# Token mixing, routed mixture of experts and a final normalisation

A Trainium2 kernel in raw Bass, and a series of changes to it. Each change is traced through the code, then its result is given.

Phase one walks four prompt groups of 512 tokens and a 32-token sample group. It stores `h` and `hn` rows to DRAM, and its gpsimd queue scatters token ids into `slot_dram`. Phase three loops over 16 experts and their 128-row blocks: gpsimd gathers rows of `hn_dram`, the tensor engine multiplies operands split into high and low parts, and the scalar engine stores each block's result to `y_dram` while handling the next block. Phase four gathers two expert rows per token, the vector engine adds them to `h` with gains and normalises, and the scalar queue stores the output. Each engine has its own queue, and counting semaphores order work between queues and between dependent instructions of one queue.

## The inputs

The reference program's inputs, by name, type and shape:

~~~text
x_prompt: float32 [1, 2048, 1024]
x_sample: float32 [1, 32, 1024]
state_pool: float32 [1, 1, 15, 512]
g_mix: float32 [1, 1024]
w_in: float32 [1, 1024, 3584]
w_pool: float32 [1, 4, 128, 128]
pool_scale: float32 [1, 512]
g_v: float32 [1, 512]
w_spatial: float32 [1, 4, 128, 128]
b_spatial: float32 [1, 4, 128]
w_up_pool: float32 [1, 512, 1024]
w_up_gmlp: float32 [1, 512, 1024]
w_out: float32 [1, 1024, 1024]
g_ffn: float32 [1, 1024]
w_group: float32 [1, 1024, 4]
b_group: float32 [1, 4]
w_router: float32 [1, 1024, 16]
b_router: float32 [1, 16]
w_gate: float32 [1, 16, 1024, 512]
w_up: float32 [1, 16, 1024, 512]
w_down: float32 [1, 16, 512, 1024]
g_final: float32 [1024]
~~~

## The kernel

This version passes the check below. Parts that the changes do not touch are left out, as marked.

~~~python
from contextlib import ExitStack
import concourse.bass as bass
from concourse import mybir
F32 = mybir.dt.float32
F32R = mybir.dt.float32r
BF16 = mybir.dt.bfloat16
I32 = mybir.dt.int32
U32 = mybir.dt.uint32
ALU = mybir.AluOpType
ACT = mybir.ActivationFunctionType
AX = mybir.AxisListType.X
P = 128
D = 1024
KD = D // P
SEQ = 2048
SAMPLE = 32
HALF = 512
KH = HALF // P
IN_COLS = 3 * HALF + 2 * D
HIST = 15
GROUP = 512
TPG = GROUP // P
NPROMPT = SEQ // GROUP
NT = SEQ // P + 1
NG, EPG = 4, 4
NE = NG * EPG
BPE = (SEQ + SAMPLE + P - 1) // P
NSLOT = NE * BPE
MAXBLK = (2 * (SEQ + SAMPLE)) // P + NE + 1
EPS = 1e-6
NREC = 10
NEG = -3.0e38
NPAN = 22
PRE = 4
SPLITS = 20
# ... lines 36 to 43 left out
def bank_uses(nt, nt_next, first):
    seq = []
    if not first:
        seq += [("u", m) for m in range(4)]
        for i in range(4):
            seq += [("ga", 2 * i), ("ga", 2 * i + 1), ("gb", 2 * i), ("gb", 2 * i + 1)]
            seq += [("P", 2 * i), ("Q", 2 * i), ("P", 2 * i + 1), ("Q", 2 * i + 1)]
    seq += [("x", t, c) for t in range(nt_next) for c in range(2)]
    if not first:
        seq += [("hn", t, c) for t in range(nt) for c in range(2)]
    if nt_next:
        seq += [("a", 0), ("a", 1), ("a", 2), ("pm", 0), ("a", 3), ("pm", 1)]
        seq += [("sp", t) for t in range(nt_next)]
        seq += [("pm", 2), ("pm", 3)]
    return {key: i for i, key in enumerate(seq)}, len(seq)
PRO_USES, N_PRO = bank_uses(0, TPG, True)
MID_USES, N_MID = bank_uses(TPG, TPG, False)
LAST_P_USES, N_LAST_P = bank_uses(TPG, 1, False)
SAM_USES, N_SAM = bank_uses(1, 0, False)
assert N_PRO % 2 == N_MID % 2 == 0
N_USES = N_PRO + (NPROMPT - 1) * N_MID + N_LAST_P + N_SAM
def wait_apart(eng, s, value, passed):
    eng.wait_ge(s, value)
    eng.sem_inc(passed, 1)
class PhaseOne:
    def __init__(self, g):
        self.g = g
        static = isinstance(g, int)
        self.pro = static and g < 0
        self.nt = 0 if self.pro else (1 if static and g == NPROMPT else TPG)
        self.n = SAMPLE if static and g == NPROMPT else GROUP
        self.rows = SAMPLE if static and g == NPROMPT else P
        self.next = not (static and g == NPROMPT)
        self.nt2 = 0 if not self.next else (1 if static and g == NPROMPT - 1 else TPG)
        self.n2 = SAMPLE if static and g == NPROMPT - 1 else GROUP
        self.rows2 = SAMPLE if static and g == NPROMPT - 1 else P
        before_last = N_PRO + (NPROMPT - 1) * N_MID
        if self.pro:
            self.uses, self.start = PRO_USES, 0
        elif static and g == NPROMPT:
            self.uses, self.start = SAM_USES, before_last + N_LAST_P
        elif static and g == NPROMPT - 1:
            self.uses, self.start = LAST_P_USES, before_last
        else:
            self.uses, self.start = MID_USES, (N_PRO + g * N_MID if static else None)
        self.before = None if self.pro else (
            (LAST_P_USES, N_LAST_P) if static and g == NPROMPT else (MID_USES, N_MID))
# ... lines 91 to 103 left out
def build(nc, x_prompt, x_sample, state_pool, g_mix, w_in, w_pool, pool_scale, g_v, w_spatial, b_spatial,
# ... lines 105 to 107 left out
    def sem(name):
        return outer.enter_context(nc.semaphore(name))
    def tiles(stack):
        def sb(name, shape, dt=F32):
            return stack.enter_context(nc.sbuf_tensor(name, shape, dt))
        return sb
    h_dram = nc.dram_tensor("h_rows", [SEQ + SAMPLE, D], F32).ap()
    hn_dram = nc.dram_tensor("hn_rows", [SEQ + SAMPLE, D], F32).ap()
    slot_dram = nc.dram_tensor("slot_ids", [P * NSLOT, 1], I32).ap()
    y_dram = nc.dram_tensor("expert_rows", [(MAXBLK + 1) * P, D], F32).ap()
    with outer:
        keep = tiles(outer)
        ident = keep("ident", [P, P])
        records = keep("records", [P, NT, NREC])
# ... lines 122 to 127 left out
        psum = [outer.enter_context(nc.psum_tensor(f"bank{b}", [P, 512], F32)) for b in range(8)]
# ... lines 129 to 132 left out
def phase_one(nc, v):
# ... lines 134 to 143 left out
    with stack:
# ... lines 145 to 159 left out
        S = sb("S", [P, 4, GROUP])
# ... lines 161 to 202 left out
        zero_i = S[:, 2, 0:NSLOT].bitcast(I32)
        histT = xb[0:16, :, 0:HALF]
        low7 = sb("low7", [P, 2, TPG], I32)
        high7 = sb("high7", [P, 2, TPG], I32)
        const_in, const_tr, const_ok, setup, dve_setup = (sem(s) for s in (
            "const_in", "const_tr", "const_ok", "setup", "dve_setup"))
        passed_pool, passed_dve = sem("passed_pool"), sem("passed_dve")
        raw_in = [sem("raw_in0"), sem("raw_in1")]
        w_hi, w_lo, half_used = sem("w_hi"), sem("w_lo"), sem("half_used")
        a_full = [sem("a0_full"), sem("a1_full")]
        a_free = [sem("a0_free"), sem("a1_free")]
        x_in = [sem("x_in0"), sem("x_in1")]
        x_ss, x_ms, x_rs, x_scaled, xT_hi = (sem(s) for s in ("x_ss", "x_ms", "x_rs", "x_scaled", "xT_hi"))
# ... lines 216 to 257 left out
        def x_rows(ph, t, nxt=True):
            g = ph.g + 1 if nxt else ph.g
            if isinstance(g, int) and g == NPROMPT:
                return x_sample[0, :, :]
            return x_prompt[0, bass.ds(g * GROUP + t * P, P), :]
        def passes(eng, body):
            body(PhaseOne(-1))
            with eng.Fori(0, NPROMPT - 1) as g:
                body(PhaseOne(g))
            body(PhaseOne(NPROMPT - 1))
            body(PhaseOne(NPROMPT))
        def wait(eng, s, value):
            if not (isinstance(value, int) and value <= 0):
                eng.wait_ge(s, value)
        def full(eng, ph, *key):
            b, q = ph.use(*key)
            eng.wait_ge(a_full[b], q + 1)
            return b
        def freed(eng, ph, *key):
            b, q = ph.use(*key)
            eng.wait_ge(a_free[b], q + 1)
        def panel_done(eng, ph, i):
            if ph.pro:
                i += 18
# ... lines 282 to 287 left out
            elif i in (14, 16, 18):
                eng.wait_ge(half_used, 3 * ph.g + 2 + (i - 14) // 2)
                return
            elif i in (15, 17):
                eng.wait_ge(o_full, ph.g * 2 * TPG + (1 if i == 15 else 2) * ph.nt)
                return
            elif i == 19:
                eng.wait_ge(v_full, (ph.g + 1) * TPG + ph.nt2)
                return
            else:
                b, q = ph.use("a", 2 * (i - 20) + 1)
            eng.wait_ge(a_full[b], q + 1)
        block_stack = ExitStack()
        block = block_stack.enter_context(nc.Block())
        @block.sync
        def _(sp):
            consts = [
                (wp_raw, v["w_pool"][0].rearrange("g c d -> c g d")),
                (wsp_raw, v["w_spatial"][0].rearrange("h i j -> i h j")),
                (bsp[:, :, :].rearrange("p h i -> p (h i)"),
                 v["b_spatial"].rearrange("a h i -> a (h i)").broadcast_to([P, HALF])),
                (gv[:, :], v["g_v"].broadcast_to([P, HALF])),
                (gmix_col[:, :], v["g_mix"][0].rearrange("(k p) -> p k", p=P)),
                (gffn_col[:, :], v["g_ffn"][0].rearrange("(k p) -> p k", p=P)),
                (pscale[:, :], v["pool_scale"][0].rearrange("(k p) -> p k", p=P)),
                (wr[:, :, 0:4], v["w_group"][0].rearrange("(k p) n -> p k n", p=P)),
                (wr[:, :, 4:20], v["w_router"][0].rearrange("(k p) n -> p k n", p=P)),
                (br[:, 0:4], v["b_group"].broadcast_to([P, NG])),
                (br[:, 4:20], v["b_router"].broadcast_to([P, NE])),
            ]
            assert len(consts) == 11
            sp.wait_ge(setup, 1)
            sp.dma_start(state[1:16, :], v["state_pool"][0, 0, :, :]).then_inc(const_in, 16)
            with nc.allow_non_contiguous_dma(reason="short columns of constants"):
                for dst, src in consts:
                    sp.dma_start(dst, src).then_inc(const_in, 16)
            def load_panel(ph, i):
                par, n = ph.panel(i)
                if not (ph.pro and i < 2):
                    sp.wait_ge(w_lo, n - 1)
                for view, src in panel_sources(i, ph.pro):
                    sp.dma_start(view(raw[par]), src).then_inc(raw_in[par], 16)
            def store_h(ph, tiles):
                for t in tiles:
                    sp.wait_ge(hn_ok, ph.g * TPG + t + 1)
                    rows = bass.ds(ph.g * GROUP + t * P, ph.rows)
                    sp.dma_start(h_dram[rows, :], h[0:ph.rows, t, :]).then_inc(h_out, 16)
                    sp.dma_start(hn_dram[rows, :], hn[0:ph.rows, t % 2, :]).then_inc(hn_out[t % 2], 16)
            def body(ph):
                count = PRE if ph.pro else (NPAN if ph.next else NPAN - PRE)
                for i in range(count):
                    load_panel(ph, i)
                    if not ph.pro and i == 15:
                        panel_done(sp, ph, 13)
                        for t in range(ph.nt):
                            sp.dma_start(h[0:ph.rows, t, :], x_rows(ph, t, False)).then_inc(res_in, 16)
                    if not ph.pro and i == 19:
                        store_h(ph, range(0, ph.nt - 2))
                    if not ph.pro and i == 20:
                        store_h(ph, range(ph.nt - 2, ph.nt))
                if not ph.next:
                    store_h(ph, range(ph.nt))
                if isinstance(ph.g, int) and ph.g == NPROMPT - 1:
                    sp.wait_ge(vf_ok, NT)
                    sp.dma_start(v["new_v"][0, 0, :, :], vf[0:SAMPLE, :]).then_inc(v_out, 16)
            passes(sp, body)
            sp.wait_ge(v_out, 16)
            sp.wait_ge(h_out, 16 * NT)
            sp.wait_ge(hn_out[0], 16 + 16 * (2 * NPROMPT + 1))
            sp.wait_ge(hn_out[1], 16 + 16 * 2 * NPROMPT)
            for c, out in ((0, v["new_pool_prompt"]), (1, v["new_pool_sample"])):
                sp.wait_ge(hist_ok, c + 1)
                sp.dma_start(out[0, 0, :, :], histT[1:16, c, :]).then_inc(hist_out, 16)
            sp.wait_ge(hist_out, 32)
        @block.gpsimd
        def _(pool):
            nc.gpsimd.memset(state, 0.0).then_inc(setup, 1)
            nc.gpsimd.memset(half_neg[:, :], -0.5).then_inc(setup, 1)
            nc.gpsimd.memset(ones[:, :], 1.0).then_inc(setup, 1)
            nc.gpsimd.memset(zero_i, 0).then_inc(setup, 1)
            nc.gpsimd.iota(iota16[:, :], pattern=[[1, NE]], base=0, channel_multiplier=0,
                           allow_small_or_imprecise_dtypes=True).then_inc(setup, 1)
            nc.gpsimd.iota(tok_all[:, :], pattern=[[P, NT]], base=0, channel_multiplier=1).then_inc(setup, 1)
            nc.gpsimd.memset(lg[:, :, 4:8], NEG).then_inc(hn_out[0], 16)
            nc.gpsimd.memset(records[:, :, :], 0.0).then_inc(hn_out[1], 16)
            nc.gpsimd.memset(running[:, :], 0.0).then_inc(setup, 1)
            pool.wait_ge(setup, 7)
            nc.gpsimd.affine_select(out=ident[:, :], in_=ones[:, :], compare_op=ALU.is_equal, fill=0.0, base=0,
                                    pattern=[[-1, P]], channel_multiplier=1).then_inc(setup, 1)
            nc.gpsimd.affine_select(out=upper[:, :], in_=ones[:, :], compare_op=ALU.is_gt, fill=0.0, base=0,
                                    pattern=[[1, P]], channel_multiplier=-1).then_inc(setup, 1)
            pool.wait_ge(const_in, 16 * 12)
            nc.gpsimd.affine_select(out=wsp_raw, in_=wsp_raw, compare_op=ALU.is_ge, fill=0.0, base=0,
                                    pattern=[[0, 4], [-1, P]], channel_multiplier=1).then_inc(setup, 1)
            pool.dma_start(slot_dram.rearrange("(p n) o -> p (n o)", p=P), zero_i).then_inc(scattered, 16)
            def rsqrt(ms_sem, value, rows, col, done):
                pool.wait_ge(ms_sem, value)
                nc.gpsimd.tensor_tensor(rs[0:rows, col:col + 1], ms[0:rows, col:col + 1], half_neg[0:rows, :],
                                        ALU.pow).then_inc(done, 1)
            def body(ph):
                first = (ph.g + 1) * TPG
                for t in range(ph.nt2):
                    if t >= 2 or not ph.pro:
                        pool.wait_ge(xT_hi, 2 * (first + t - 1))
                    pool.dma_start(xb[0:ph.rows2, t % 2, :], x_rows(ph, t)).then_inc(x_in[t % 2], 16)
                    if t:
                        rsqrt(x_ms, first + t, ph.rows2, (t - 1) % 2, x_rs)
                if ph.nt2:
                    rsqrt(x_ms, first + ph.nt2, ph.rows2, (ph.nt2 - 1) % 2, x_rs)
                for t in range(ph.nt):
                    rsqrt(h_ms, ph.g * TPG + t + 1, ph.rows, 8 + t, h_rs)
                for t in range(ph.nt2):
                    rsqrt(v_ms, first + t + 1, ph.rows2, 4 + t, v_rs)
                if ph.nt:
                    pool.wait_ge(dest_ok, ph.g + 1)
                    wait_apart(pool, scattered, 16 + 32 * TPG * ph.g, passed_pool)
                    for t in range(ph.nt):
                        for c in range(2):
                            nc.gpsimd.indirect_dma_start(
                                out=slot_dram,
                                out_offset=bass.IndirectOffsetOnAxis(ap=dest[0:ph.rows, c, t:t + 1], axis=0),
                                in_=tok[0:ph.rows, t:t + 1], in_offset=None).then_inc(scattered, 16)
            passes(pool, body)
            pool.wait_ge(scattered, 16 + 32 * NT)
        @block.scalar
        def _(act):
            act.wait_ge(const_in, 16 * 12)
            act.wait_ge(setup, 10)
            nc.scalar.activation(wp[0][:, :, :], wp_raw, ACT.Copy).then_inc(const_ok, 1)
            act.wait_ge(const_tr, 1)
# ... lines 418 to 429 left out
            def body(ph):
# ... lines 431 to 473 left out
                if not ph.pro:
                    if not ph.next:
                        split(ph, 16)
                    split(ph, 17)
                    if ph.next:
                        split(ph, 18)
                    for t in range(ph.nt):
                        act.wait_ge(h_part, g * 2 * TPG + ph.nt + t + 1)
                        if t:
                            act.wait_ge(h_ss, g * TPG + t)
                        nc.scalar.activation(junk[0:ph.rows, :], h[0:ph.rows, t, :], ACT.Square,
                                             accum_out=ss[0:ph.rows, 8 + t:9 + t]).then_inc(h_ss, 1)
                    if ph.next:
                        split(ph, 19)
                if ph.next:
                    split(ph, o + 2)
# ... lines 490 to 531 left out
        def _(dve):
            tt, ts, stt = nc.vector.tensor_tensor, nc.vector.tensor_scalar, nc.vector.scalar_tensor_tensor
            lo = lambda out, x, hi: tt(out, x, hi.bitcast(F32), ALU.subtract)
            dve.wait_ge(setup, 10)
            for m in range(4):
                ts(corr[:, m, :], iota16[:, :], 1.0, float(2 << m), ALU.add, ALU.min)
# ... lines 538 to 544 left out
            for k in range(KD):
                ts(wr[:, k, :], wr[:, k, :], gffn_col[:, k:k + 1], None, ALU.mult)
            dve.wait_ge(scattered, 16)
            dve.wait_ge(const_ok, 1)
            lo(wp[1][:, :, :], wp_raw, wp[0][:, :, :])
# ... lines 550 to 553 left out
            def split(ph, i):
                par, n = ph.panel(i)
                dve.wait_ge(w_hi, n + 1)
                for view, k in panel_scales(i, ph.pro):
                    if k is None:
                        last = lo(view(wl[par]), view(raw[par]), view(wh[par]))
                    else:
                        last = stt(view(wl[par]), view(raw[par]), gmix_col[:, k:k + 1], view(wh[par]).bitcast(F32),
                                   ALU.mult, ALU.subtract)
                last.then_inc(w_lo, 1)
            def mean(ss_sem, value, rows, col, width, done):
                dve.wait_ge(ss_sem, value)
                ts(ms[0:rows, col:col + 1], ss[0:rows, col:col + 1], 1.0 / width, EPS, ALU.mult, ALU.add)\
                    .then_inc(done, 1)
            def rows_of_x(ph, t):
                r, num = ph.rows2, (ph.g + 1) * TPG + t
                mean(x_ss, num + 1, r, t % 2, D, x_ms)
                dve.wait_ge(x_rs, num + 1)
                ts(xb[0:r, t % 2, :], xb[0:r, t % 2, :], rs[0:r, t % 2:t % 2 + 1], None, ALU.mult).then_inc(x_scaled, 1)
                for c in range(2):
                    b = full(dve, ph, "x", t, c)
# ... lines 575 to 611 left out
            def pooled(ph, m):
# ... lines 613 to 624 left out
                d = win[(m + 1) % 2][:, 0:n2]
                stt(d, src[:, 16:end], 1.0 / (2 << m), ext[:, 16:end], ALU.mult, ALU.subtract).then_inc(d_ok, 1)
                dve.wait_ge(d_hi, (ph.g + 1) * 4 + m + 1)
                lo(dd[1][:, m % 2, 0:n2], d, dd[0][:, m % 2, 0:n2]).then_inc(d_lo, 1)
            def pa_low(ph, m):
                b = full(dve, ph, "pm", m)
                dve.wait_ge(pa_hi, (ph.g + 1) * 4 + m + 1)
                stt(pa[1][:, m, 0:ph.n2], bankA[b][:, 0:ph.n2], pscale[:, m:m + 1], pa[0][:, m, 0:ph.n2].bitcast(F32),
                    ALU.mult, ALU.subtract).then_inc(a_free[b], 1)
            def spatial(ph, t):
                r = ph.rows2
# ... lines 636 to 680 left out
            def place(ph):
# ... lines 682 to 701 left out
                if isinstance(g, int):
                    nc.vector.tensor_copy(records[0:r, g * TPG:g * TPG + nt, :], rec[0:r, 0:nt, :])
                else:
                    nc.vector.tensor_copy(records[0:r, bass.ds(g * TPG, TPG), :], rec[0:r, :, :])
                dve.drain()
                stt(dest_f[0:r, :, 0:nt], low7[0:r, :, 0:nt], float(NSLOT), high7[0:r, :, 0:nt], ALU.mult, ALU.add)
                wait_apart(dve, scattered, 16 + 32 * TPG * g, passed_dve)
                dve.drain()
                which = slice(g * TPG, g * TPG + nt) if isinstance(g, int) else bass.ds(g * TPG, TPG)
                nc.vector.tensor_copy(tok[:, 0:nt], tok_all[:, which])
                for c in range(2):
                    last = stt(dest[0:r, c, 0:nt], rec[0:r, 0:nt, 2 + c], float(BPE), dest_f[0:r, c, 0:nt],
                               ALU.mult, ALU.add)
                last.then_inc(dest_ok, 1)
            def body(ph):
# ... lines 717 to 720 left out
                else:
                    for i in range(2):
                        split(ph, i + 1)
                        for m in (2 * i, 2 * i + 1):
                            b = full(dve, ph, "u", m)
                            t1 = win[m % 2][:, 0:n]
                            tt(t1, bankA[b][:, 0:n], S[:, m, 0:n], ALU.mult).then_inc(a_free[b], 1)
                            dve.wait_ge(pb_hi, g * 4 + m + 1)
                            lo(pb[1][:, m, 0:n], t1, pb[0][:, m, 0:n]).then_inc(pb_ok, 1)
                    for i in range(4):
# ... lines 731 to 733 left out
                        for c in range(2):
                            m = 2 * i + c
                            for kind, (gate, name) in enumerate((("ga", "P"), ("gb", "Q"))):
                                freed(dve, ph, gate, m)
                                b = full(dve, ph, name, m)
                                part = S[:, 2 * kind + c, 0:n]
                                tt(part, bankA[b][:, 0:n], part, ALU.mult).then_inc(a_free[b], 1)
                            dve.drain()
                            t1 = win[m % 2][:, 0:n]
# ... lines 743 to 965 left out
def phase_three(nc, v):
# ... lines 967 to 973 left out
    with stack:
# ... lines 975 to 979 left out
        x = sb("x_rows", [P, D])
        xT = [sb("ex_hi", [P, KD, P], F32R), sb("ex_lo", [P, KD, P], F32R)]
        sg = sb("sg", [P, HALF])
        hid = sb("hid", [P, HALF])
        hT = [sb("hT_hi", [P, KH, P], F32R), sb("hT_lo", [P, KH, P], F32R)]
        y = sb("y_rows", [P, D])
        blank = sb("blank", [P, D])
        slots = sb("slots", [P, NSLOT], I32)
        idx = sb("idx", [P, 1], I32)
        blk_f = sb("blk_f", [P, NE])
        blk_i = sb("blk_i", [P, NE], I32)
        sums = [sb("sums0", [P, NE]), sb("sums1", [P, NE])]
        first_row = sb("first_row", [P, NE])
        top = sb("top", [P, NT])
        exps = sb("exps", [P, NT, NG + 1])
        parts = sb("parts", [P, 2, NT])
        onehot = sb("onehot", [P, 2, NT, NE])
        rows_f = sb("rows_f", [P, 2, NT])
        passed_pool, passed_act = sem("passed_pool3"), sem("passed_act")
        slots_in, tab_ok, exps_in, exps_ok = (sem(n) for n in ("slots_in", "tab_ok", "exps_in", "exps_ok"))
        gate_in, up_in, down_in = sem("gate_in"), sem("up_in"), sem("down_in")
        blank_ok, blanks_out = sem("blank_ok"), sem("blanks_out")
        e_hi, e_lo = sem("e_hi"), sem("e_lo")
        idx_ok, x_rows_in = sem("idx_ok"), sem("x_rows_in")
        x_tr = sem("x_tr")
        ex_hi, ex_lo = sem("ex_hi"), sem("ex_lo")
        g_done, u1_done, sg_ok, hid_ok = (sem(n) for n in ("g_done", "u1_done", "sg_ok", "hid_ok"))
        gu_done = sem("gu_done")
# ... lines 1008 to 1011 left out
        y_out = sem("y_out")
        def experts(eng, per_expert, per_block):
            with eng.Fori(0, NE) as e:
                lo = eng.value_load(blk_tab[0:1, bass.ds(e, 1)], min_val=0, max_val=MAXBLK - 1)
# ... lines 1016 to 1019 left out
        with nc.Block() as block:
            @block.sync
            def _(sp):
                sp.dma_start(slots[:, :], slot_dram.rearrange("(p n) o -> p (n o)", p=P)).then_inc(slots_in, 16)
                def load(e, first):
                    which = slice(0, 1) if first else bass.ds(e, 1)
                    view = lambda w: w[0, which, :, :].rearrange("a (k p) f -> p (a k) f", p=P)
                    if not first:
                        sp.wait_ge(e_lo, SPLITS * e + (KD - SPLITS))
                    sp.dma_start(raw_gu[:, 0:KD, :], view(v["w_gate"])).then_inc(gate_in, 16)
                    if not first:
                        sp.wait_ge(e_lo, SPLITS * e + (2 * KD - SPLITS))
                    sp.dma_start(raw_gu[:, KD:2 * KD, :], view(v["w_up"])).then_inc(up_in, 16)
                    if not first:
                        sp.wait_ge(e_lo, SPLITS * e)
                    sp.dma_start(raw_d[:, :, :], view(v["w_down"])).then_inc(down_in, 16)
                load(0, True)
                sp.wait_ge(tab_ok, 1)
                sp.wait_ge(blank_ok, 1)
                total = sp.value_load(blk_tab[0:1, 2 * NE - 1:2 * NE], min_val=1, max_val=MAXBLK - 1)
                with sp.Fori(0, total + 1) as j:
                    sp.sem_inc(blanks_out, 16)
                with sp.Fori(total + 1, MAXBLK + 1) as j:
                    sp.dma_start(y_dram[bass.ds(j * P, P), :], blank[:, :]).then_inc(blanks_out, 16)
                with sp.Fori(1, NE) as e:
                    load(e, False)
                sp.wait_ge(blanks_out, 16 * (MAXBLK + 1))
            @block.gpsimd
            def _(pool):
                nc.gpsimd.memset(y[:, :], 0.0).then_inc(y_out, 16)
                nc.gpsimd.memset(idx[:, :], 0).then_inc(x_tr, 1)
                nc.gpsimd.memset(blank[:, :], 0.0).then_inc(blank_ok, 1)
                pool.wait_ge(slots_in, 16)
                pool.wait_ge(tab_ok, 1)
                def fetch(col, j):
                    wait_apart(pool, x_tr, j + 1, passed_pool)
                    nc.gpsimd.tensor_copy(idx[:, :], slots[:, col]).then_inc(idx_ok, 1)
                    wait_apart(pool, idx_ok, j + 1, passed_pool)
                    nc.gpsimd.indirect_dma_start(out=x[:, :], out_offset=None, in_=hn_dram,
                                                 in_offset=bass.IndirectOffsetOnAxis(ap=idx[:, 0:1], axis=0))\
                        .then_inc(x_rows_in, 16)
                def per_block(e, lo, j):
                    col = nc.s_assert_within(pool.snap(e * BPE + j - lo), 0, NSLOT - 1,
                                              skip_runtime_bounds_check_because="an expert has at most BPE blocks")
                    fetch(bass.ds(col, 1), j)
                experts(pool, lambda e, lo: None, per_block)
                total = pool.value_load(blk_tab[0:1, 2 * NE - 1:2 * NE], min_val=1, max_val=MAXBLK)
                fetch(slice(0, 1), total)
            @block.scalar
            def _(act):
                act.wait_ge(exps_in, 1)
                nc.scalar.activation(exps[:, :, :], exps[:, :, :], ACT.Exp).then_inc(exps_ok, 1)
                act.wait_ge(tab_ok, 1)
                def rows_high(count, j2):
                    act.wait_ge(x_tr, count)
                    for c in range(2):
                        nc.scalar.activation(xT[0][:, 4 * c:4 * c + 4, :],
                                             bankX[c][:, :].rearrange("p (k i) -> p k i", k=4), ACT.Copy)\
                            .then_inc(ex_hi, 1)
                rows_high(2, None)
                def split(e, lo):
                    act.wait_ge(gu_done, lo + 1)
                    act.wait_ge(gate_in, 16 * e + 16)
                    for k in range(2 * KD):
                        if k == KD:
                            act.wait_ge(up_in, 16 * e + 16)
                        nc.scalar.activation(gu[0][:, k, :], raw_gu[:, k, :], ACT.Copy,
                                             scale=gffn_col[:, k % KD:k % KD + 1]).then_inc(e_hi, 1)
                    act.wait_ge(down_in, 16 * e + 16)
                    act.wait_ge(y_done, lo + 1)
                    for k in range(KH):
                        nc.scalar.activation(dn[0][:, k, :], raw_d[:, k, :], ACT.Copy).then_inc(e_hi, 1)
                def per_block(e, lo, j):
                    act.wait_ge(y_done, j + 1)
                    act.wait_ge(y_out, 16 * j + 16)
                    for c in range(2):
                        nc.scalar.activation(y[:, c * HALF:(c + 1) * HALF], bankY[c][:, :], ACT.Copy).then_inc(y_read, 1)
                    act.wait_ge(g_done, j + 1)
                    nc.scalar.activation(sg[:, :], bankG[:, :], ACT.Sigmoid).then_inc(sg_ok, 1)
                    act.wait_ge(y_read, 2 * j + 2)
                    act.dma_start(y_dram[bass.ds(j * P, P), :], y[:, :]).then_inc(y_out, 16)
                    act.wait_ge(th_done, 2 * j + 1)
                    nc.scalar.activation(hT[0][:, 0:2, :], bankH[0][:, 0:2 * P].rearrange("p (k i) -> p k i", k=2),
                                         ACT.Copy).then_inc(hT_hi, 1)
                    rows_high(j + 3, j)
                    act.wait_ge(th_done, 2 * j + 2)
                    nc.scalar.activation(hT[0][:, 2:4, :], bankH[1][:, 0:2 * P].rearrange("p (k i) -> p k i", k=2),
                                         ACT.Copy).then_inc(hT_hi, 1)
                experts(act, split, per_block)
                total = act.value_load(blk_tab[0:1, 2 * NE - 1:2 * NE], min_val=1, max_val=MAXBLK)
                act.wait_ge(y_done, total + 1)
                act.wait_ge(y_out, 16 * total + 16)
                for c in range(2):
                    nc.scalar.activation(y[:, c * HALF:(c + 1) * HALF], bankY[c][:, :], ACT.Copy).then_inc(y_read, 1)
                act.wait_ge(y_read, 2 * total + 2)
                act.dma_start(y_dram[bass.ds(total * P, P), :], y[:, :]).then_inc(y_out, 16)
                wait_apart(act, y_out, 16 * total + 32, passed_act)
            @block.vector
            def _(dve):
                tt, ts, stt = nc.vector.tensor_tensor, nc.vector.tensor_scalar, nc.vector.scalar_tensor_tensor
                copy = nc.vector.tensor_copy
                lo_half = lambda out, a, hi: tt(out, a, hi.bitcast(F32), ALU.subtract)
                for b in bankY:
# ... lines 1123 to 1139 left out
                dve.drain()
                copy(blk_tab[:, 0:NE], blk_f[:, :]).then_inc(tab_ok, 1)
                ts(first_row[:, :], blk_f[:, :], 1.0, float(P), ALU.add, ALU.mult).then_inc(hT_lo, 1)
                nc.vector.reduce_max(top[:, :], records[:, :, 6:10], axis=AX)
                dve.drain()
# ... lines 1145 to 1167 left out
                dve.drain()
                tt(gains[:, 1, :], gains[:, 0, :], second, ALU.mult).then_inc(gu_done, 1)
                def rows_low(count):
                    for c in range(2):
# ... lines 1172 to 1175 left out
                def split(e, lo):
                    for k in range(2 * KD):
                        dve.wait_ge(e_hi, SPLITS * e + k + 1)
                        stt(gu[1][:, k, :], raw_gu[:, k, :], gffn_col[:, k % KD:k % KD + 1],
                            gu[0][:, k, :].bitcast(F32), ALU.mult, ALU.subtract).then_inc(e_lo, 1)
                    for k in range(KH):
                        dve.wait_ge(e_hi, SPLITS * e + 2 * KD + k + 1)
                        lo_half(dn[1][:, k, :], raw_d[:, k, :], dn[0][:, k, :]).then_inc(e_lo, 1)
                def hidden_low(c):
                    lo_half(hT[1][:, 2 * c:2 * c + 2, :], bankH[c][:, 0:2 * P].rearrange("p (k i) -> p k i", k=2),
                            hT[0][:, 2 * c:2 * c + 2, :]).then_inc(hT_lo, 1)
                def per_block(e, lo, j):
                    dve.wait_ge(sg_ok, j + 1)
                    tt(sg[:, :], bankG[:, :], sg[:, :], ALU.mult)
                    dve.drain()
                    dve.wait_ge(u1_done, j + 1)
                    tt(hid[:, 0:256], bankU[0][:, 0:256], sg[:, 0:256], ALU.mult).then_inc(hid_ok, 1)
                    dve.wait_ge(hT_hi, 2 * j + 1)
                    hidden_low(0)
                    dve.wait_ge(gu_done, j + 2)
                    tt(hid[:, 256:512], bankU[1][:, 0:256], sg[:, 256:512], ALU.mult).then_inc(hid_ok, 1)
                    rows_low(2 * j + 3)
                    dve.wait_ge(hT_hi, 2 * j + 2)
                    hidden_low(1)
                experts(dve, split, per_block)
            @block.tensor
            def _(pe):
                def rows_of_x(count):
                    pe.wait_ge(x_rows_in, count)
                    for c in range(2):
                        for k in range(4):
                            last = nc.tensor.transpose(bankX[c][:, k * P:(k + 1) * P],
                                                       x[:, (4 * c + k) * P:(4 * c + k + 1) * P], ident[:, :])
                    last.then_inc(x_tr, 1)
                pe.wait_ge(tab_ok, 1)
                rows_of_x(16)
                def accumulate(out, a, ka, w, kw, cols, n, total):
                    nc.tensor.matmul(out, a[0][:, ka, :], w[0][:, kw, cols], start=(n == 0), stop=False)
                    nc.tensor.matmul(out, a[0][:, ka, :], w[1][:, kw, cols], start=False, stop=False)
                    return nc.tensor.matmul(out, a[1][:, ka, :], w[0][:, kw, cols], start=False, stop=(n == total - 1))
                def hidden_transposed(c):
                    for k in range(2):
                        last = nc.tensor.transpose(bankH[c][:, k * P:(k + 1) * P],
                                                   hid[:, (2 * c + k) * P:(2 * c + k + 1) * P], ident[:, :])
                    last.then_inc(th_done, 1)
                def per_block(e, lo, j):
                    pe.wait_ge(ex_lo, 2 * j + 2)
                    pe.wait_ge(hT_lo, 2 * j + 1)
                    for k in range(KD):
                        pe.wait_ge(e_lo, SPLITS * e + k + 1)
                        last = accumulate(bankG[:, :], xT, k, gu, k, slice(0, HALF), k, KD)
                    last.then_inc(g_done, 1)
                    for k in range(KD):
                        pe.wait_ge(e_lo, SPLITS * e + KD + k + 1)
                        last = accumulate(bankU[0][:, 0:256], xT, k, gu, KD + k, slice(0, 256), k, KD)
                    last.then_inc(u1_done, 1)
                    for k in range(KD):
                        last = accumulate(bankU[1][:, 0:256], xT, k, gu, KD + k, slice(256, 512), k, KD)
                        if k == 4:
                            pe.wait_ge(hid_ok, 2 * j + 1)
                            hidden_transposed(0)
                    last.then_inc(gu_done, 1)
                    rows_of_x(16 * j + 32)
                    pe.wait_ge(y_read, 2 * j + 2)
                    pe.wait_ge(e_lo, SPLITS * e + SPLITS)
                    pe.wait_ge(hT_lo, 2 * j + 2)
                    for k in range(KH):
                        if k == 2:
                            pe.wait_ge(hT_lo, 2 * j + 3)
                        for half in range(2):
                            last = accumulate(bankY[half][:, :], hT, k, dn, k, slice(half * HALF, (half + 1) * HALF),
                                              k, KH)
                        if k == 0:
                            pe.wait_ge(hid_ok, 2 * j + 2)
                            hidden_transposed(1)
                    last.then_inc(y_done, 1)
                experts(pe, lambda e, lo: None, per_block)
def phase_four(nc, v):
    sem, gains, rows_i, h_dram, y_dram = (v[k] for k in ("sem", "gains", "rows_i", "h_dram", "y_dram"))
    DEPTH = 4
    stack = ExitStack()
    with stack:
# ... lines 1258 to 1262 left out
        idx = [sb(f"idx{b}", [P, 2], I32) for b in range(DEPTH)]
        gc = sb("gc", [P, DEPTH, 2])
        sq = sb("sq", [P, D], BF16)
        ss = sb("ss4", [P, DEPTH])
        ms = sb("ms4", [P, DEPTH])
        rs = sb("rs4", [P, DEPTH])
        gf_in, idx4, passed_pool = sem("gf_in"), sem("idx4"), sem("passed_pool4")
        h_in = [sem(f"h_in{b}") for b in range(DEPTH)]
        r_in = [sem(f"r_in{b}") for b in range(DEPTH)]
        sum_ok, ss_ok, ms_ok, root_ok, out_ok = (sem(n) for n in ("sum_ok", "ss_ok", "ms_ok", "root_ok", "out_ok"))
        stored = [sem(f"stored{b}") for b in range(DEPTH)]
        def tile_loop(eng, per_tile):
            with eng.Fori(0, (NT - 1) // DEPTH) as i:
                for b in range(DEPTH):
                    per_tile(i, b, P)
            per_tile((NT - 1) // DEPTH, 0, SAMPLE)
        with nc.Block() as block:
            @block.sync
            def _(sp):
                sp.dma_start(gf[:, :], v["g_final"].rearrange("(a n) -> a n", a=1).broadcast_to([P, D])).then_inc(gf_in, 16)
                def load(i, b, r):
                    sp.wait_ge(out_ok, DEPTH * i + b + 1)
                    sp.dma_start(hb[0:r, b, :], h_dram[bass.ds((i * DEPTH + b) * P, r), :]).then_inc(h_in[b], 16)
                tile_loop(sp, load)
            @block.gpsimd
            def _(pool):
                for b in range(DEPTH):
                    nc.gpsimd.memset(out[:, b, :], 0.0).then_inc(stored[b], 16)
                for b in range(DEPTH):
                    nc.gpsimd.memset(idx[b][:, :], 0).then_inc(out_ok, 1)
                def gather(i, b, r):
                    pool.wait_ge(out_ok, DEPTH * i + b + 1)
                    col = bass.ds(i * DEPTH + b, 1)
                    nc.gpsimd.tensor_copy(idx[b][:, :], rows_i[:, :, col].rearrange("p c o -> p (c o)")).then_inc(idx4, 1)
                    wait_apart(pool, idx4, DEPTH * i + b + 1, passed_pool)
                    for c in range(2):
                        nc.gpsimd.indirect_dma_start(out=yr[b][c][0:r, :], out_offset=None, in_=y_dram,
                                                     in_offset=bass.IndirectOffsetOnAxis(ap=idx[b][0:r, c:c + 1], axis=0))\
                            .then_inc(r_in[b], 16)
                tile_loop(pool, gather)
            @block.vector
            def _(dve):
                ts, stt = nc.vector.tensor_scalar, nc.vector.scalar_tensor_tensor
                dve.wait_ge(gf_in, 16)
                def add_up(i, b, r):
                    n = DEPTH * i + b + 1
                    nc.vector.tensor_copy(gc[:, b, :], gains[:, :, bass.ds(i * DEPTH + b, 1)].rearrange("p c o -> p (c o)"))
                    dve.drain()
                    dve.wait_ge(h_in[b], 16 * i + 16)
                    dve.wait_ge(r_in[b], 32 * i + 32)
                    hr = hb[0:r, b, :]
                    stt(hr, yr[b][0][0:r, :], gc[0:r, b, 0:1], hr, ALU.mult, ALU.add)
                    dve.drain()
                    stt(hr, yr[b][1][0:r, :], gc[0:r, b, 1:2], hr, ALU.mult, ALU.add).then_inc(sum_ok, 1)
                    dve.wait_ge(ss_ok, n)
                    ts(ms[0:r, b:b + 1], ss[0:r, b:b + 1], 1.0 / D, EPS, ALU.mult, ALU.add).then_inc(ms_ok, 1)
                    dve.wait_ge(root_ok, n)
                    nc.vector.reciprocal(rs[0:r, b:b + 1], rs[0:r, b:b + 1])
                    dve.drain()
                    dve.wait_ge(stored[b], 16 * i + 16)
                    stt(out[0:r, b, :], hr, rs[0:r, b:b + 1], gf[0:r, :], ALU.mult, ALU.mult).then_inc(out_ok, 1)
                tile_loop(dve, add_up)
            @block.scalar
            def _(act):
                def root(i, b, r):
                    n = DEPTH * i + b + 1
                    act.wait_ge(sum_ok, n)
                    nc.scalar.activation(sq[0:r, :], hb[0:r, b, :], ACT.Square, accum_out=ss[0:r, b:b + 1]).then_inc(ss_ok, 1)
                    act.wait_ge(ms_ok, n)
                    nc.scalar.activation(rs[0:r, b:b + 1], ms[0:r, b:b + 1], ACT.Sqrt).then_inc(root_ok, 1)
                    act.wait_ge(out_ok, n + DEPTH)
                    if r == P:
                        act.dma_start(v["y_prompt"][0, bass.ds((i * DEPTH + b) * P, P), :], out[:, b, :])\
                            .then_inc(stored[b], 16)
                    else:
                        act.dma_start(v["y_sample"][0, :, :], out[0:r, b, :]).then_inc(stored[b], 16)
                tile_loop(act, root)
                for b in range(DEPTH):
                    act.wait_ge(stored[b], 16 + 16 * ((NT - 1) // DEPTH) + (16 if b == 0 else 0))
_INS = ["x_prompt", "x_sample", "state_pool", "g_mix", "w_in", "w_pool", "pool_scale", "g_v", "w_spatial",
        "b_spatial", "w_up_pool", "w_up_gmlp", "w_out", "g_ffn", "w_group", "b_group", "w_router", "b_router",
        "w_gate", "w_up", "w_down", "g_final"]
_OUTS = [(1, SEQ, D), (1, SAMPLE, D), (1, 1, HIST, HALF), (1, 1, HIST, HALF), (1, 1, SAMPLE, HALF)]
def kernel(**inputs):
# ... lines 1347 to 1351 left out
    for name in _INS:
        a = np.ascontiguousarray(inputs[name])
        arrays[f"in_{name}"] = a
        args.append(nc.dram_tensor(f"in_{name}", a.shape, mybir.dt.from_np(a.dtype), kind="ExternalInput").ap())
    for i, shape in enumerate(_OUTS):
        args.append(nc.dram_tensor(f"out_{i}", shape, F32, kind="ExternalOutput").ap())
# ... lines 1358 to 1361 left out
~~~

## The check

Each version is built for the chip and then run in the instruction-level simulator with its race detector on. The run must end, and the outputs must be finite and agree with the reference within bounds. A version can fail by a data race (a PSUM bank conflict among them), a semaphore race, a deadlock, NaN or inf, wrong values, a read of memory that it has not written, or a refusal by the build. The simulator fills memory that was never written with NaN and refuses most reads of bytes that still belong to an earlier tile.

## Change 1, to the kernel above

~~~diff
--- before.py
+++ after.py
@@ -1034,21 +1034,12 @@
                         sp.wait_ge(e_lo, SPLITS * e)
                     sp.dma_start(raw_d[:, :, :], view(v["w_down"])).then_inc(down_in, 16)
                 load(0, True)
-                sp.wait_ge(tab_ok, 1)
-                sp.wait_ge(blank_ok, 1)
-                total = sp.value_load(blk_tab[0:1, 2 * NE - 1:2 * NE], min_val=1, max_val=MAXBLK - 1)
-                with sp.Fori(0, total + 1) as j:
-                    sp.sem_inc(blanks_out, 16)
-                with sp.Fori(total + 1, MAXBLK + 1) as j:
-                    sp.dma_start(y_dram[bass.ds(j * P, P), :], blank[:, :]).then_inc(blanks_out, 16)
                 with sp.Fori(1, NE) as e:
                     load(e, False)
-                sp.wait_ge(blanks_out, 16 * (MAXBLK + 1))
             @block.gpsimd
             def _(pool):
                 nc.gpsimd.memset(y[:, :], 0.0).then_inc(y_out, 16)
                 nc.gpsimd.memset(idx[:, :], 0).then_inc(x_tr, 1)
-                nc.gpsimd.memset(blank[:, :], 0.0).then_inc(blank_ok, 1)
                 pool.wait_ge(slots_in, 16)
                 pool.wait_ge(tab_ok, 1)
                 def fetch(col, j):
~~~

The change removes the sync engine's loops that stored zeros from `blank` into the blocks of `y_dram` past `total`, with their waits, and the memset of `blank`. Two things are to be checked: whether every row of `y_dram` that the indirect gather in `phase_four` counts as reading has been written, and whether no remaining wait depends on `blank_ok` or `blanks_out`.

On the scalar queue `per_block` stores `y` into `y_dram[bass.ds(j * P, P), :]` once per block j. The tail waits for `y_out` at `16 * total + 16`, the memset plus `total` stores, and then stores block `total`. Blocks 0 to `total` are written; later ones, up to MAXBLK = 49, keep NaN. The gather fetches only the rows named in `idx[b][0:r, c:c + 1]`. Expert rows begin at `first_row`, which is 128 times (first block + 1), because each block is stored while the next is handled. Named rows therefore lie in blocks 1 to `total`, all written, and the wait for `16 * total + 32` has them landed.

`blank_ok` was raised by the deleted memset and awaited by the deleted sync line. `blanks_out` was raised and awaited in the deleted sync lines. What sync keeps, `load(e, False)`, waits on `e_lo` only: 8, 16 and 20 for e = 1. The vector `split` of expert 0 supplies 2·8 + 4 = 20 increments, so these waits are met.

Verdict: it passes the check.

Result: the version passed the check.

## Change 2, to the kernel above

~~~diff
--- before.py
+++ after.py
@@ -206,7 +206,6 @@
         high7 = sb("high7", [P, 2, TPG], I32)
         const_in, const_tr, const_ok, setup, dve_setup = (sem(s) for s in (
             "const_in", "const_tr", "const_ok", "setup", "dve_setup"))
-        passed_pool, passed_dve = sem("passed_pool"), sem("passed_dve")
         raw_in = [sem("raw_in0"), sem("raw_in1")]
         w_hi, w_lo, half_used = sem("w_hi"), sem("w_lo"), sem("half_used")
         a_full = [sem("a0_full"), sem("a1_full")]
@@ -400,7 +399,7 @@
                     rsqrt(v_ms, first + t + 1, ph.rows2, 4 + t, v_rs)
                 if ph.nt:
                     pool.wait_ge(dest_ok, ph.g + 1)
-                    wait_apart(pool, scattered, 16 + 32 * TPG * ph.g, passed_pool)
+                    pool.wait_ge(scattered, 16 + 32 * TPG * ph.g)
                     for t in range(ph.nt):
                         for c in range(2):
                             nc.gpsimd.indirect_dma_start(
@@ -705,7 +704,7 @@
                     nc.vector.tensor_copy(records[0:r, bass.ds(g * TPG, TPG), :], rec[0:r, :, :])
                 dve.drain()
                 stt(dest_f[0:r, :, 0:nt], low7[0:r, :, 0:nt], float(NSLOT), high7[0:r, :, 0:nt], ALU.mult, ALU.add)
-                wait_apart(dve, scattered, 16 + 32 * TPG * g, passed_dve)
+                dve.wait_ge(scattered, 16 + 32 * TPG * g)
                 dve.drain()
                 which = slice(g * TPG, g * TPG + nt) if isinstance(g, int) else bass.ds(g * TPG, TPG)
                 nc.vector.tensor_copy(tok[:, 0:nt], tok_all[:, which])
@@ -995,7 +994,6 @@
         parts = sb("parts", [P, 2, NT])
         onehot = sb("onehot", [P, 2, NT, NE])
         rows_f = sb("rows_f", [P, 2, NT])
-        passed_pool, passed_act = sem("passed_pool3"), sem("passed_act")
         slots_in, tab_ok, exps_in, exps_ok = (sem(n) for n in ("slots_in", "tab_ok", "exps_in", "exps_ok"))
         gate_in, up_in, down_in = sem("gate_in"), sem("up_in"), sem("down_in")
         blank_ok, blanks_out = sem("blank_ok"), sem("blanks_out")
@@ -1052,9 +1050,9 @@
                 pool.wait_ge(slots_in, 16)
                 pool.wait_ge(tab_ok, 1)
                 def fetch(col, j):
-                    wait_apart(pool, x_tr, j + 1, passed_pool)
+                    pool.wait_ge(x_tr, j + 1)
                     nc.gpsimd.tensor_copy(idx[:, :], slots[:, col]).then_inc(idx_ok, 1)
-                    wait_apart(pool, idx_ok, j + 1, passed_pool)
+                    pool.wait_ge(idx_ok, j + 1)
                     nc.gpsimd.indirect_dma_start(out=x[:, :], out_offset=None, in_=hn_dram,
                                                  in_offset=bass.IndirectOffsetOnAxis(ap=idx[:, 0:1], axis=0))\
                         .then_inc(x_rows_in, 16)
@@ -1113,7 +1111,7 @@
                     nc.scalar.activation(y[:, c * HALF:(c + 1) * HALF], bankY[c][:, :], ACT.Copy).then_inc(y_read, 1)
                 act.wait_ge(y_read, 2 * total + 2)
                 act.dma_start(y_dram[bass.ds(total * P, P), :], y[:, :]).then_inc(y_out, 16)
-                wait_apart(act, y_out, 16 * total + 32, passed_act)
+                act.wait_ge(y_out, 16 * total + 32)
             @block.vector
             def _(dve):
                 tt, ts, stt = nc.vector.tensor_tensor, nc.vector.tensor_scalar, nc.vector.scalar_tensor_tensor
@@ -1266,7 +1264,7 @@
         ss = sb("ss4", [P, DEPTH])
         ms = sb("ms4", [P, DEPTH])
         rs = sb("rs4", [P, DEPTH])
-        gf_in, idx4, passed_pool = sem("gf_in"), sem("idx4"), sem("passed_pool4")
+        gf_in, idx4 = sem("gf_in"), sem("idx4")
         h_in = [sem(f"h_in{b}") for b in range(DEPTH)]
         r_in = [sem(f"r_in{b}") for b in range(DEPTH)]
         sum_ok, ss_ok, ms_ok, root_ok, out_ok = (sem(n) for n in ("sum_ok", "ss_ok", "ms_ok", "root_ok", "out_ok"))
@@ -1294,7 +1292,7 @@
                     pool.wait_ge(out_ok, DEPTH * i + b + 1)
                     col = bass.ds(i * DEPTH + b, 1)
                     nc.gpsimd.tensor_copy(idx[b][:, :], rows_i[:, :, col].rearrange("p c o -> p (c o)")).then_inc(idx4, 1)
-                    wait_apart(pool, idx4, DEPTH * i + b + 1, passed_pool)
+                    pool.wait_ge(idx4, DEPTH * i + b + 1)
                     for c in range(2):
                         nc.gpsimd.indirect_dma_start(out=yr[b][c][0:r, :], out_offset=None, in_=y_dram,
                                                      in_offset=bass.IndirectOffsetOnAxis(ap=idx[b][0:r, c:c + 1], axis=0))\
~~~

The change replaces every `wait_apart` call with a plain `wait_ge` on the same semaphore and value, and drops the `passed` semaphores. Two things are to be checked: whether each indirect DMA on the gpsimd queue still starts only after its `scattered`, `idx_ok` or `idx4` wait, and whether nothing that remains needs the increments of the `passed` semaphores.

`scattered` gets 16 from the zero fill of `slot_dram`, then 4 tiles × 2 × 16 = 128 = `32 * TPG` per prompt group. The plain wait for `16 + 32 * TPG * ph.g` stands directly ahead of the group's scatters. In `fetch` the copy raises `idx_ok` by one and the wait asks for `j + 1`; in `gather` the copy raises `idx4` and the wait asks for `DEPTH * i + b + 1`. The Trainium skill's page "DMA: Bandwidth & Descriptors" states that a DMA's semaphore wait happens on the issuing sequencer before dispatch. Each indirect DMA thus still starts behind its wait.

The `passed` semaphores entered only as the last argument of `wait_apart`, where `eng.sem_inc(passed, 1)` raised them; declarations and calls go together. The two non-gpsimd sites keep their real condition. `dve.wait_ge(scattered, ...)` still protects `tok` and `dest` from being rewritten under the earlier scatters. The scalar tail still waits for `16 * total + 32`, the memset's 16 plus `total` + 1 stores.

Verdict: it passes the check.

Result: the version passed the check.

## Change 3, on top of change 2

~~~diff
--- before.py
+++ after.py
@@ -62,9 +62,6 @@
 SAM_USES, N_SAM = bank_uses(1, 0, False)
 assert N_PRO % 2 == N_MID % 2 == 0
 N_USES = N_PRO + (NPROMPT - 1) * N_MID + N_LAST_P + N_SAM
-def wait_apart(eng, s, value, passed):
-    eng.wait_ge(s, value)
-    eng.sem_inc(passed, 1)
 class PhaseOne:
     def __init__(self, g):
         self.g = g
@@ -111,8 +108,8 @@
         def sb(name, shape, dt=F32):
             return stack.enter_context(nc.sbuf_tensor(name, shape, dt))
         return sb
-    h_dram = nc.dram_tensor("h_rows", [SEQ + SAMPLE, D], F32).ap()
-    hn_dram = nc.dram_tensor("hn_rows", [SEQ + SAMPLE, D], F32).ap()
+    h_dram = nc.dram_tensor("h_rows", [NT * P, D], F32).ap()
+    hn_dram = nc.dram_tensor("hn_rows", [NT * P, D], F32).ap()
     slot_dram = nc.dram_tensor("slot_ids", [P * NSLOT, 1], I32).ap()
     y_dram = nc.dram_tensor("expert_rows", [(MAXBLK + 1) * P, D], F32).ap()
     with outer:
@@ -326,8 +323,8 @@
                     sp.wait_ge(w_lo, n - 1)
                 for view, src in panel_sources(i, ph.pro):
                     sp.dma_start(view(raw[par]), src).then_inc(raw_in[par], 16)
-            def store_h(ph, tiles):
-                for t in tiles:
+            def store_h(ph):
+                for t in range(ph.nt):
                     sp.wait_ge(hn_ok, ph.g * TPG + t + 1)
                     rows = bass.ds(ph.g * GROUP + t * P, ph.rows)
                     sp.dma_start(h_dram[rows, :], h[0:ph.rows, t, :]).then_inc(h_out, 16)
@@ -341,11 +338,9 @@
                         for t in range(ph.nt):
                             sp.dma_start(h[0:ph.rows, t, :], x_rows(ph, t, False)).then_inc(res_in, 16)
                     if not ph.pro and i == 19:
-                        store_h(ph, range(0, ph.nt - 2))
-                    if not ph.pro and i == 20:
-                        store_h(ph, range(ph.nt - 2, ph.nt))
+                        store_h(ph)
                 if not ph.next:
-                    store_h(ph, range(ph.nt))
+                    store_h(ph)
                 if isinstance(ph.g, int) and ph.g == NPROMPT - 1:
                     sp.wait_ge(vf_ok, NT)
                     sp.dma_start(v["new_v"][0, 0, :, :], vf[0:SAMPLE, :]).then_inc(v_out, 16)
@@ -478,8 +473,6 @@
                         split(ph, 18)
                     for t in range(ph.nt):
                         act.wait_ge(h_part, g * 2 * TPG + ph.nt + t + 1)
-                        if t:
-                            act.wait_ge(h_ss, g * TPG + t)
                         nc.scalar.activation(junk[0:ph.rows, :], h[0:ph.rows, t, :], ACT.Square,
                                              accum_out=ss[0:ph.rows, 8 + t:9 + t]).then_inc(h_ss, 1)
                     if ph.next:
@@ -982,7 +975,6 @@
         hid = sb("hid", [P, HALF])
         hT = [sb("hT_hi", [P, KH, P], F32R), sb("hT_lo", [P, KH, P], F32R)]
         y = sb("y_rows", [P, D])
-        blank = sb("blank", [P, D])
         slots = sb("slots", [P, NSLOT], I32)
         idx = sb("idx", [P, 1], I32)
         blk_f = sb("blk_f", [P, NE])
@@ -996,7 +988,6 @@
         rows_f = sb("rows_f", [P, 2, NT])
         slots_in, tab_ok, exps_in, exps_ok = (sem(n) for n in ("slots_in", "tab_ok", "exps_in", "exps_ok"))
         gate_in, up_in, down_in = sem("gate_in"), sem("up_in"), sem("down_in")
-        blank_ok, blanks_out = sem("blank_ok"), sem("blanks_out")
         e_hi, e_lo = sem("e_hi"), sem("e_lo")
         idx_ok, x_rows_in = sem("idx_ok"), sem("x_rows_in")
         x_tr = sem("x_tr")
@@ -1032,21 +1023,12 @@
                         sp.wait_ge(e_lo, SPLITS * e)
                     sp.dma_start(raw_d[:, :, :], view(v["w_down"])).then_inc(down_in, 16)
                 load(0, True)
-                sp.wait_ge(tab_ok, 1)
-                sp.wait_ge(blank_ok, 1)
-                total = sp.value_load(blk_tab[0:1, 2 * NE - 1:2 * NE], min_val=1, max_val=MAXBLK - 1)
-                with sp.Fori(0, total + 1) as j:
-                    sp.sem_inc(blanks_out, 16)
-                with sp.Fori(total + 1, MAXBLK + 1) as j:
-                    sp.dma_start(y_dram[bass.ds(j * P, P), :], blank[:, :]).then_inc(blanks_out, 16)
                 with sp.Fori(1, NE) as e:
                     load(e, False)
-                sp.wait_ge(blanks_out, 16 * (MAXBLK + 1))
             @block.gpsimd
             def _(pool):
                 nc.gpsimd.memset(y[:, :], 0.0).then_inc(y_out, 16)
                 nc.gpsimd.memset(idx[:, :], 0).then_inc(x_tr, 1)
-                nc.gpsimd.memset(blank[:, :], 0.0).then_inc(blank_ok, 1)
                 pool.wait_ge(slots_in, 16)
                 pool.wait_ge(tab_ok, 1)
                 def fetch(col, j):
@@ -1093,7 +1075,7 @@
                     for c in range(2):
                         nc.scalar.activation(y[:, c * HALF:(c + 1) * HALF], bankY[c][:, :], ACT.Copy).then_inc(y_read, 1)
                     act.wait_ge(g_done, j + 1)
-                    nc.scalar.activation(sg[:, :], bankG[:, :], ACT.Sigmoid).then_inc(sg_ok, 1)
+                    nc.scalar.activation(sg[:, :], bankG[:, :], ACT.Silu).then_inc(sg_ok, 1)
                     act.wait_ge(y_read, 2 * j + 2)
                     act.dma_start(y_dram[bass.ds(j * P, P), :], y[:, :]).then_inc(y_out, 16)
                     act.wait_ge(th_done, 2 * j + 1)
@@ -1184,8 +1166,6 @@
                             hT[0][:, 2 * c:2 * c + 2, :]).then_inc(hT_lo, 1)
                 def per_block(e, lo, j):
                     dve.wait_ge(sg_ok, j + 1)
-                    tt(sg[:, :], bankG[:, :], sg[:, :], ALU.mult)
-                    dve.drain()
                     dve.wait_ge(u1_done, j + 1)
                     tt(hid[:, 0:256], bankU[0][:, 0:256], sg[:, 0:256], ALU.mult).then_inc(hid_ok, 1)
                     dve.wait_ge(hT_hi, 2 * j + 1)
~~~

The change pads `h_dram` and `hn_dram`, stores all tiles at panel 19, drops the `h_ss` wait, the `blank` stores and `wait_apart`, and uses `Silu` for the gate. Two things are to be checked: whether `hn_ok` can reach every tile's count before panel 20 is loaded, and whether all rows of `hn_dram` and `y_dram` that the gathers count as reading are written.

`store_h(ph)` at i == 19 waits for `hn_ok` up to `ph.g * TPG + 4` ahead of `load_panel(ph, 20)`. Scattered token ids end at row 2079 and empty slots hold 0, so the padding rows 2080 to 2175 are not named. Expert rows lie in the stored blocks 1 to `total`.

What decides first is the dropped `act.wait_ge(h_ss, g * TPG + t)`. Square t = 0 writes `junk[0:ph.rows, :]` and raises `h_ss` on completion; Square t = 1 writes the same `junk`. The remaining wait, on `h_part`, concerns the `h` tile being read, not the earlier Square. The Trainium skill's page "ScalarE: Activation LUTs" says back-to-back ACTIVATEs overlap by about 93 ns, and here neither a wait for the first Square nor an explicit drain stands between the two writes.

That is an unordered write after write on `junk`, a data race. The sums go to separate columns `8 + t`, so the two Squares share `junk` alone.

Verdict: it fails with a data race.

Result: the version failed with a data race.

~~~text
RaceCondition: Single-core race (core 0)
WRITE(junk) without proper synchronization with prior op WRITE(junk) which is Activation instruction #187, but this WRITE is only synchronized with Activation instructions through #186.
Prior Instruction I-1018 : ACT Activation wait:S[h_part]>=R[Activation_tmp_1015] out=[dt.bfloat16@junk_set:[[1024, 128], [1, 1024]], dt.float32@ss_set+8:[[12, 128], [1, 1]]] in=[dt.float32@h_set:[[4096, 128], [1, 1024]], 0, 1, 0] func=ActivationFunctionType.Square  update:S[h_ss]++1
Current Instruction I-1022 : ACT Activation wait:S[h_part]>=R[Activation_tmp_1019] out=[dt.bfloat16@junk_set:[[1024, 128], [1, 1024]], dt.float32@ss_set+9:[[12, 128], [1, 1]]] in=[dt.float32@h_set+1024:[[4096, 128], [1, 1024]], 0, 1, 0] func=ActivationFunctionType.Square  update:S[h_ss]++1
~~~

## Change 4, on top of change 2

~~~diff
--- before.py
+++ after.py
@@ -62,9 +62,6 @@
 SAM_USES, N_SAM = bank_uses(1, 0, False)
 assert N_PRO % 2 == N_MID % 2 == 0
 N_USES = N_PRO + (NPROMPT - 1) * N_MID + N_LAST_P + N_SAM
-def wait_apart(eng, s, value, passed):
-    eng.wait_ge(s, value)
-    eng.sem_inc(passed, 1)
 class PhaseOne:
     def __init__(self, g):
         self.g = g
@@ -1032,16 +1029,8 @@
                         sp.wait_ge(e_lo, SPLITS * e)
                     sp.dma_start(raw_d[:, :, :], view(v["w_down"])).then_inc(down_in, 16)
                 load(0, True)
-                sp.wait_ge(tab_ok, 1)
-                sp.wait_ge(blank_ok, 1)
-                total = sp.value_load(blk_tab[0:1, 2 * NE - 1:2 * NE], min_val=1, max_val=MAXBLK - 1)
-                with sp.Fori(0, total + 1) as j:
-                    sp.sem_inc(blanks_out, 16)
-                with sp.Fori(total + 1, MAXBLK + 1) as j:
-                    sp.dma_start(y_dram[bass.ds(j * P, P), :], blank[:, :]).then_inc(blanks_out, 16)
                 with sp.Fori(1, NE) as e:
                     load(e, False)
-                sp.wait_ge(blanks_out, 16 * (MAXBLK + 1))
             @block.gpsimd
             def _(pool):
                 nc.gpsimd.memset(y[:, :], 0.0).then_inc(y_out, 16)
~~~

The change deletes the unused `wait_apart` and the sync engine's loops that stored `blank` into the blocks of `y_dram` past `total`, leaving the memset of `blank` in place. Two things are to be checked: whether no remaining wait needs `blanks_out` or the removed sync waits, and whether every row of `y_dram` that the gather in `phase_four` counts as reading has been written.

`blanks_out` was raised by the two deleted loops, and its wait for `16 * (MAXBLK + 1)` = 800 is deleted with them. The sync waits on `tab_ok` and `blank_ok` served the load of `total` and the stores of `blank`, also gone. They did not protect the weight buffers, since `load(0, True)` already fills `raw_gu` and `raw_d` ahead of them. The later loads wait on `e_lo`: for e = 1 at 8, 16 and 20, out of the 20 increments of expert 0's `split`. The kept memset raises `blank_ok` and blocks nothing. The version it starts from already uses plain waits where `wait_apart` stood.

The scalar queue stores block j of `y_dram` in `per_block` and block `total` in its tail, so blocks 0 to `total` are written, and the tail waits for `y_out` at `16 * total + 32`. The gather reads one row per index. Expert rows start at `first_row`, 128 · (first block + 1), so the indices name rows of blocks 1 to `total`. The unwritten blocks beyond are not fetched.

Verdict: it passes the check.

Result: the version passed the check.
